# A change to a kernel

A Trainium2 kernel in raw Bass. Each change is traced through the code before it is run; then its result is given, and at the end why.

## The inputs

From the reference program:

~~~python
D_MODEL = 2048
BATCH = 1
SEQ = 512
DEPTH = 1
DEC_BATCH = 8
DEC_SEQ = 8
PAST_LEN = 4096
PAGE_SIZE = 128
N_META = 16
MIX_W = D_MODEL
RET_HEADS = 4
RET_DK = (MIX_W // 2) // RET_HEADS
RET_DV = (MIX_W // 2) // RET_HEADS
RET_CHUNK = 128
RET_THETA = 10000.0
SWA_HD = 64
SWA_HEADS = (MIX_W // 2) // SWA_HD
SWA_KV_HEADS = 2
SWA_GROUP = SWA_HEADS // SWA_KV_HEADS
WINDOW = 128
BUF_LEN = min(WINDOW, PAST_LEN)
ROPE_THETA = 500000.0
ROT_DIM = SWA_HD // 4
FFN_HIDDEN = -(-8 * D_MODEL // (3 * 256)) * 256
ALPHA = (2.0 * DEPTH) ** 0.25
BETA = (8.0 * DEPTH) ** -0.25
LN_EPS = 1e-5
NEG_INF = -1e30
PROJ_SIZES = (RET_HEADS * RET_DK, RET_HEADS * RET_DK, RET_HEADS * RET_DV, RET_HEADS * RET_DV,
              SWA_HEADS * SWA_HD, SWA_KV_HEADS * SWA_HD, SWA_KV_HEADS * SWA_HD)
PROJ_W = sum(PROJ_SIZES)
kernel_name = "hymba_retention_swa_sink_deepnorm_step"
_drawn_inputs = setup_inputs
def setup_inputs(seed: int = 0) -> dict:
    key = jax.random.key(seed)
    ks = jax.random.split(key, 20)
    f32 = jnp.float32
    nrm = lambda k, shape, s: jax.random.normal(k, shape, f32) * s
    return {
        "x_prompt": nrm(ks[0], (BATCH, SEQ, D_MODEL), 1.0),
        "x_sample": nrm(ks[1], (DEC_BATCH, DEC_SEQ, D_MODEL), 1.0),
        "state_ret": nrm(ks[2], (DEPTH, DEC_BATCH, RET_HEADS, RET_DK, RET_DV), 0.5),
        "cache_swa_k": nrm(ks[3], (DEPTH, DEC_BATCH, BUF_LEN, SWA_KV_HEADS, SWA_HD), 1.0),
        "cache_swa_v": nrm(ks[4], (DEPTH, DEC_BATCH, BUF_LEN, SWA_KV_HEADS, SWA_HD), 1.0),
        "meta_tokens": nrm(ks[5], (N_META, D_MODEL), 1.0),
        "ln_emb_g": 1.0 + nrm(ks[6], (D_MODEL,), 0.02),
        "ln_emb_b": nrm(ks[7], (D_MODEL,), 0.02),
        "w_in": nrm(ks[8], (DEPTH, D_MODEL, PROJ_W), D_MODEL ** -0.5),
        "w_out": nrm(ks[9], (DEPTH, MIX_W, D_MODEL), BETA * MIX_W ** -0.5),
        "swa_sinks": nrm(ks[10], (DEPTH, SWA_HEADS), 0.5),
        "ln_mix_g": 1.0 + nrm(ks[11], (DEPTH, D_MODEL), 0.02),
        "ln_mix_b": nrm(ks[12], (DEPTH, D_MODEL), 0.02),
        "w_ffn_gate": nrm(ks[13], (DEPTH, D_MODEL, FFN_HIDDEN), D_MODEL ** -0.5),
        "w_ffn_up": nrm(ks[14], (DEPTH, D_MODEL, FFN_HIDDEN), D_MODEL ** -0.5),
        "w_ffn_down": nrm(ks[15], (DEPTH, FFN_HIDDEN, D_MODEL), BETA * FFN_HIDDEN ** -0.5),
        "ln_ffn_g": 1.0 + nrm(ks[16], (DEPTH, D_MODEL), 0.02),
        "ln_ffn_b": nrm(ks[17], (DEPTH, D_MODEL), 0.02),
    }
def setup_inputs(seed=0):
    import zlib
    import numpy as np
    out = dict(_drawn_inputs(seed))
    spreads = {}
    factors = {'swa_sinks': 8.0,
     'ln_mix_g': 2.794,
     'ln_mix_b': 2.792,
     'ln_ffn_g': 2.906,
     'ln_ffn_b': 2.826}
    for name, (base, spread) in spreads.items():
        noise = np.random.default_rng([zlib.crc32(name.encode()), seed]).standard_normal(out[name].shape)
        drawn = base * np.exp(spread * noise) if base else spread * noise
        out[name] = __import__('jax').numpy.asarray(drawn.astype(out[name].dtype))
    for name, factor in factors.items():
        out[name] = (out[name] * factor).astype(out[name].dtype)
    return out
~~~

## The kernel

This version passes the check below. Parts that the changes do not touch are left out, as marked.

~~~python
from contextlib import ExitStack, contextmanager
import numpy as np
import concourse.bass as bass
from concourse import mybir
F32 = mybir.dt.float32
F32R = mybir.dt.float32r
ALU = mybir.AluOpType
ACT = mybir.ActivationFunctionType
AX_X = mybir.AxisListType.X
P = 128
D = 2048
SEQ, N_META = 512, 16
DEC_B, DEC_T = 8, 8
PAST = 4096
HEADS, DK = 4, 256
HD, WINDOW, ROT = 64, 128, 16
FFN = 5632
LN_EPS = 1e-5
ALPHA = 2.0 ** 0.25
TP = N_META + SEQ
TS = DEC_B * DEC_T
T = TP + TS
NT = T // 2
M0 = N_META
TL = T - M0
NL = TL // 2
KT = D // P
KP = 4
# ... lines 29 to 34 left out
CHUNKS = [(0, N_META)] + [(N_META + 128 * c, 128) for c in range(4)] + [(TP, TS)]
# ... lines 36 to 43 left out
PER_HEAD = 2 + 3 * NO
SAMPLE_STEPS = 12
GB = DEC_B // 2
# ... lines 47 to 52 stand in the diff
DOWN_LOOPS = 4
POOL_ROWS = 6
CACHE_SLOTS = 3
def shape_constants():
# ... lines 57 to 61 left out
    half = ROT // 2
# ... lines 63 to 97 left out
    neg = f(-1e30)
# ... lines 99 to 115 left out
        self.eng, self.sem, self.base, self.n = eng, sem, 0, 0
    def link(self, ins, met=None):
# ... lines 118 to 131 left out
def hymba_step_kernel(nc, I, O):
    with ExitStack() as ctx:
        RB = KT * T * 4
        R0, R1, R2, R3, R4 = (n * RB for n in range(5))
# ... lines 136 to 138 left out
        def at(name, shape, off, dt=F32):
            return nc.alloc_sbuf_tensor_at(name, shape, dt, offset=base + off)
# ... lines 141 to 150 left out
        yb = at("yb", [P, KT, T], R1)[:, :, M0:T]
# ... lines 152 to 159 left out
        small = keep("small", [P, 160])
# ... lines 161 to 215 left out
        ptn = sp("ptn", [TS, 2, P])
        os_ = sp("os_", [P, 8, TS])
        osm = sp("osm", [P, 8, TS])
# ... lines 219 to 228 stand in the diff
        mean = ta("mean", [P, TL])
        T_OFF = ta.off
        ones = ta("ones", [P, P])
        shift = ta("shift", [P, TL])
        acc_s = ta("acc_s", [P, TL])
        acc_q = ta("acc_q", [P, TL])
        msq = at("msq", [P, TL], R0)
        cg = at("cg", [P, 2, TL], R5)
        cu = at("cu", [P, 2, TL], R5 + 2 * TL * 4)
# ... lines 238 to 240 left out
        W_OFF = (END - UNIT) // 32 * 32
        unit_raw = [at("unit_raw0", [P, 2, HK, 2 * P], W_OFF),
                    at("unit_raw1", [P, 2, HK, 2 * P], 4 * OPB)]
        SLOTS_AT = (R2 + 10 * OPB, R1 + RB // 2, R1 + RB // 2 + 2 * SLOT)
        uh = [at(f"uh{i}", [P, HK, P], o, F32R) for i, o in enumerate(SLOTS_AT)]
        ul = [at(f"ul{i}", [P, HK, P], o + SLOT, F32R) for i, o in enumerate(SLOTS_AT)]
        assert 4 * OPB + UNIT <= R1 + RB // 2 and R1 + RB // 2 + 4 * SLOT <= R2
        assert R2 + 10 * OPB + 2 * SLOT <= R4 + 3 * SLOTS * PIECE and T_OFF + 2 * SLOT + 512 <= W_OFF
        DRING = KP * P * SLOTS * 4
        raw_d = at("raw_d", [P, SLOTS, KP, P], W_OFF)
# ... lines 251 to 262 stand in the diff
        h_dram = nc.dram_tensor("h_dram", (D, TL), F32).ap()
        f_dram = nc.dram_tensor("f_dram", (FFN, TL), F32).ap()
        G = ctx.enter_context(nc.psum_tensor("G", [P, 2, 2, 512], F32))
        A = ctx.enter_context(nc.psum_tensor("A", [P, 4, 512], F32))
        def gt(par):
            return G[:, par, :, 0:NT]
        def gl(par):
            return G[:, par, :, 0:NL]
        def halves(ap):
            return ap.rearrange("p (h t) -> p h t", h=2)
        def f32(ap):
            return ap.bitcast(F32)
        def sem(name):
            return ctx.enter_context(nc.semaphore(name))
# ... lines 277 to 280 left out
        g_free = [sem(f"g_free{i}") for i in range(2)]
# ... lines 282 to 285 left out
        piece_used = sem("piece_used")
# ... lines 287 to 371 left out
        var_ready = sem("var_ready")
        dev_ready = sem("dev_ready")
        centred = sem("centred")
# ... lines 375 to 380 stand in the diff
        unit_in = [sem(f"unit_in{i}") for i in range(2)]
        w_sum = sem("w_sum")
        unit_hi = sem("unit_hi")
        unit_lo = sem("unit_lo")
        product_done = sem("product_done")
# ... lines 386 to 389 left out
        f_out = sem("f_out")
# ... lines 391 to 402 left out
        B_SWA = RET_BLOCKS * HEADS
        B_OUT = B_SWA + 10
        B_FFN = B_OUT + KT
        DN = KT // KP
        B_LAST = B_FFN + (GROUPS - 1) * DN
        U_IN = KT // 2
        U_OUT = U_IN + B_OUT // 2
# ... lines 410 to 417 stand in the diff
        TT = [(128 * i, 128) for i in range(4)] + [(SEQ, TS)]
        def ret_cols(h):
            return [V_COL + h * DK, V_COL + 128 + h * DK, K_COL + h * DK, K_COL + 128 + h * DK,
# ... lines 421 to 425 left out
        def wait_apart(eng, s, count, met=vec_ready, n=1):
            if isinstance(count, int):
                eng.wait_ge(s, count)
                return
            count = eng.to_reg(count)
# ... lines 431 to 439 stand in the diff
            def pieces(b, src, col):
                for q in range(SLOTS):
                    wait_apart(sp_, piece_lo, b * 4 + (q + 1), piece_lo, 4)
                    sp_.dma_start(raw[:, q], src[q * 512:(q + 1) * 512, bass.ds(col, P)].rearrange(
                        "(k p) n -> p k n", p=P)).then_inc(raw_in[q], 16)
            def out_pieces(b, i, half):
                for q in range(SLOTS):
                    wait_apart(sp_, piece_lo, b * 4 + (q + 1), piece_lo, 4)
# ... lines 448 to 450 left out
            def down(b, g, rb):
                for q in range(SLOTS):
                    sp_.wait_ge(piece_lo, b * 4 + (q + 1))
                    sp_.dma_start(raw_d[:, q], w_down[bass.ds(g * 512, 512), bass.ds(rb * 512 + q * P, P)].rearrange(
                        "(k p) n -> p k n", p=P)).then_inc(raw_in[q], 16)
# ... lines 456 to 462 stand in the diff
                for z, col in enumerate(ret_cols(h)):
                    pieces(h * RET_BLOCKS + z, w_in, col)
            pieces(B_SWA, w_in, SK_COL)
            pieces(B_SWA + 1, w_in, SV_COL)
            with sp_.Fori(0, 8) as j:
                pieces(j + (B_SWA + 2), w_in, j * P + SQ_COL)
# ... lines 469 to 486 stand in the diff
            with sp_.Fori(1, GROUPS) as g:
                with sp_.Fori(0, DN) as rb_:
                    down(g * DN + (rb_ + B_FFN), g, rb_)
            for tt, (t0, n) in enumerate(TT):
                sp_.wait_ge(y_done, tt + 1)
                dst = O["y_s"].rearrange("b t d -> (b t) d") if tt == 4 else O["y_p"][0, t0:t0 + n, :]
                sp_.dma_start(dst, yo[0:n, tt, :]).then_inc(y_out, 16)
            sp_.wait_ge(y_out, 16 * len(TT))
        @block.tensor
        def _(pe):
            def piece(b, q, par, use, hi, lo, first=False, ks=(0, KP), t0=0):
                nt = NT if t0 == 0 else NL
                if ks[0] == 0:
                    pe.wait_ge(piece_lo, b * 4 + (q + 5))
                    if q == 0 and not first:
                        pe.wait_ge(g_free[par], use)
                if first:
                    pe.wait_ge(x_lo, KP * q + ks[1])
                for k in range(*ks):
                    kk = KP * q + k
                    for w, x, one in ((wh, hi, kk == 0), (wh, lo, False), (wl, hi, False)):
                        for n in range(2):
                            mm = pe.matmul(G[:, par, n, 0:nt], w[:, q, k, :], x[:, kk, t0 + n * nt:t0 + (n + 1) * nt],
# ... lines 510 to 512 left out
            def down(b, gs, use, qs_=range(SLOTS)):
                for q in qs_:
                    pe.wait_ge(piece_lo, b * 4 + (q + 5))
                    pe.wait_ge(g_free[q % 2], use + q // 2)
                    for n in range(2):
                        for k in range(KP):
                            for w, x, one in ((wh_d, fh, k == 0), (wh_d, fl, False), (wl_d, fh, False)):
                                mm = pe.matmul(G[:, q % 2, n, 0:NL], w[:, q, k, :], x[gs][:, k, n * NL:(n + 1) * NL],
                                               start=one, stop=(k == KP - 1 and w is wl_d))
                    mm.then_inc(piece_used, 1)
            def out_piece(b, q, use, half, ks=(0, KP)):
# ... lines 524 to 527 left out
                for k in range(*ks):
                    kk = half * (KT // 2) + q % 2 * KP + k
                    for w, x, one in ((wh, mh, q % 2 == 0 and k == 0), (wh, ml, False), (wl, mh, False)):
                        for n in range(2):
                            mm = pe.matmul(G[:, q // 2, n, 0:NL], w[:, q, k, :], x[:, kk, M0 + n * NL:M0 + (n + 1) * NL],
# ... lines 533 to 539 left out
            for k in range(KT):
                if k >= 2:
                    pe.wait_ge(g_free[k % 2], k // 2)
                for c, n in enumerate(IN_TILES):
                    if k == 0:
                        pe.wait_ge(in_normed, c + 1)
                    bank, col = (k % 2 * 2 + c // 3, c % 3 * 128)
# ... lines 547 to 770 left out
            def cache_logits(b):
# ... lines 772 to 776 left out
                for kv in range(2):
# ... lines 778 to 780 left out
                    mm = pe.matmul(A[r, 1, P:P + TS], q_b, k2[r, kv, TP:T], start=True, stop=True)
# ... lines 782 to 788 left out
            def cache_weigh(b):
                pe.wait_ge(c_kept, b + 1)
                for kv in range(2):
# ... lines 792 to 795 left out
                    mm = pe.matmul(o, v_tok[0:TS, 5, r], ptn[:, b % 2, r], start=False, stop=(b == DEC_B - 1),
# ... lines 797 to 813 left out
            def column_sums(x, bank=0):
                for n in range(2):
                    mm = pe.matmul(A[:, bank + n, 0:NL], ones[:, :], x[:, n * NL:(n + 1) * NL], start=True, stop=True)
                return mm
            pe.wait_ge(osm_lo, 1)
            for q in range(SLOTS):
                out_piece(B_OUT + KT // 2, q, U_OUT2, 1)
                if q == 0:
                    pe.wait_ge(ones_ready, 3)
                    column_sums(yb[:, 0, :]).then_inc(shift_part, 1)
            with pe.Fori(1, KT // 2) as i:
                for q in range(SLOTS):
                    out_piece(i + (B_OUT + KT // 2), q, i + U_OUT2, 1)
            pe.wait_ge(shift_ready, 1)
            pe.wait_ge(sum_done, KT + 1)
# ... lines 829 to 839 stand in the diff
                elif j == 4:
                    pe.wait_ge(part_kept, u * 3 + 2)
                elif j == 6:
                    pe.wait_ge(block_done, u * 4 + 1)
                bank = (G[:, 0, 0, 0:NL], G[:, 0, 1, 0:NL], G[:, 1, 0, 0:NL], G[:, 1, 1, 0:NL]) if par == 0 else \
                    tuple(A[:, i, 0:NL] for i in range(4))
                out = bank[(0, 1, 0, 2, 0, 3, 1)[j]]
                one = j in (0, 1, 3, 5)
                xh_, xl_ = ops_hl[j]
                for k in range(HK):
                    for n, (w, x) in enumerate(((uh, xh_), (uh, xl_), (ul, xh_))):
# ... lines 851 to 864 stand in the diff
                    down(g * DN + (r + B_FFN), gs, (g * DN + r) * 2 + U_FFN)
            pe.wait_ge(block_done, 4 * (UNITS - 1))
            pe.wait_ge(f_lo, KP)
            for r in range(DN):
                down(B_FFN + r, 0, U_FFN + 2 * r)
            with pe.Fori(0, DOWN_LOOPS) as i:
                downs(i * 2 + 1, 1)
                downs(i * 2 + 2, 0)
            pe.wait_ge(f_lo, KP * (GROUPS - 1))
            with pe.Fori(0, DN) as r:
                down(r + (B_LAST - DN), 1, r * 2 + (U_LAST - 2 * DN))
            pe.wait_ge(f_lo, KP * GROUPS)
            pe.wait_ge(block_done, 4 * UNITS)
            def turn_out(rb_, tts=range(len(TT))):
                for par in range(2):
                    pe.wait_ge(g_free[par], U_LAST + 2 * rb_ + 2)
# ... lines 881 to 895 left out
        def _(act):
# ... lines 897 to 909 left out
            for i, n in enumerate(IN_TILES):
# ... lines 911 to 913 left out
                act.activation(xin[0:n, i, :], xin[0:n, i, :], ACT.Identity, bias=small[0:n, in_col(4, i)],
                               scale=small[0:n, in_col(3, i)]).then_inc(in_normed, 1)
# ... lines 916 to 1101 left out
            act.copy(mh[:, 8:16, TP:T], osm[:, :, :]).then_inc(osm_hi, 1)
            def square(r, par, done):
                act.wait_ge(g_free[par], done)
                if not isinstance(r, int) or r >= 2:
                    act.wait_ge(squares_done, r - 1)
                act.activation(ln_t[:, par, :], yb[:, r, :] if isinstance(r, int) else
                               yb[:, bass.ds(r, 1), :].rearrange("p o t -> p (o t)"), ACT.Square).then_inc(squared, 1)
# ... lines 1109 to 1112 left out
            with act.Fori(1, KT // 2 - 1) as i:
                hi(i + (b + 1), 0)
                square(i * 2 - 1, 1, i + U_OUT2)
                hi(i + (b + 1), 1)
# ... lines 1117 to 1125 stand in the diff
            act.activation(rstd[:, :], rstd[:, :], ACT.Sqrt).then_inc(dev_ready, 1)
            k1, k2_ = slice(0, HK), slice(HK, KT)
            t_a, t_b = slice(0, NL), slice(NL, TL)
            def operand_hi(j, src, neg=False):
                if neg:
                    act.activation(ops_hl[j][0][:, :, :], src, ACT.Identity, scale=-1.0).then_inc(op_hi, 1)
                else:
                    act.copy(ops_hl[j][0][:, :, :], src).then_inc(op_hi, 1)
            def weight_hi(u, par, j, slot, sets=None):
                raw_ = unit_raw[par]
                if j == 0:
                    act.wait_ge(unit_in[par], sets)
                if j in (1, 2, 3, 4):
                    act.wait_ge(w_sum, u * 4 + (0, 2, 3, 4, 4)[j])
                src = (raw_[:, 0, :, 0:P], raw_[:, 0, :, P:2 * P], t2[:, :, :], t2[:, :, :], t1[:, :, :],
                       raw_[:, 1, :, 0:P], raw_[:, 1, :, P:2 * P])[j]
                act.copy(uh[slot][:, :, :], src).then_inc(unit_hi, 1)
            def keep_part(par, part):
                bank = G[:, 0, 0, 0:NL] if par == 0 else A[:, 0, 0:NL]
# ... lines 1145 to 1163 stand in the diff
                    weight_hi(u, par, j, slots[j], m * 32 + 32)
# ... lines 1165 to 1207 stand in the diff
                act.copy(fh[gs][:, k, :], f_raw[gs][:, k, :]).then_inc(f_hi, 1)
            def hi_d(b, q):
                hi(b, q, to=wh_d, of=raw_d)
            act.wait_ge(product_done, S_LAST + 2)
            for k in range(KP):
                f_split(0, 0, k)
            act.wait_ge(product_done, UNITS * PROD - 2)
            keep_part(1, 2)
            act.wait_ge(unit_lo, S_LAST)
            for q in range(SLOTS):
                hi_d(B_FFN, q)
            def downs(b0, f_count, gs, q_free):
                with act.Fori(0, DN) as r:
                    act.wait_ge(f_in[gs], f_count)
                    act.wait_ge(piece_used, q_free)
# ... lines 1223 to 1249 left out
        def _(dve):
# ... lines 1251 to 1264 left out
            for i, n in enumerate(IN_TILES):
                dve.wait_ge(x_in[i], 32 if i == 4 else 16)
                for k in range(4):
                    ins = dve.bn_stats(small[0:n, 6 * k:6 * k + 6], xin[0:n, i, 512 * k:512 * (k + 1)])
# ... lines 1269 to 1512 left out
            def complete(b, q, r):
# ... lines 1514 to 1516 left out
                dve.tensor_tensor(y, y, gl(q // 2), ALU.add).then_inc(g_free[q // 2], 1)
# ... lines 1518 to 1520 left out
            dve.tensor_scalar(halves(shift[:, :]), A[:, 0:2, 0:NL], float(KT), None, ALU.mult).then_inc(shift_ready, 1)
# ... lines 1522 to 1526 left out
            with dve.Fori(1, KT // 2 - 1) as i:
                for q in range(SLOTS):
                    lo(i + (b + 1), q)
                    if q % 2:
# ... lines 1531 to 1536 stand in the diff
            dve.wait_ge(var_part, 1)
            dve.scalar_tensor_tensor(out=halves(rstd[:, :]), in0=A[:, 2:4, 0:NL], scalar=LN_EPS, in1=halves(msq[:, :]),
                                     op0=ALU.add, op1=ALU.subtract).then_inc(var_ready, 1)
            dve.wait_ge(dev_ready, 1)
            c.link(dve.reciprocal(rstd[:, :], rstd[:, :]))
# ... lines 1542 to 1555 stand in the diff
            def weight_sum(u, par, n, sets=None):
                raw_ = unit_raw[par]
                a11, a21, a12, a22 = raw_[:, 0, :, 0:P], raw_[:, 0, :, P:], raw_[:, 1, :, 0:P], raw_[:, 1, :, P:]
                if n == 0:
                    dve.wait_ge(unit_in[par], sets)
                    if not isinstance(u, int) or u > 0:
                        dve.wait_ge(unit_lo, u * PROD - 2)
                elif n == 2:
                    dve.wait_ge(w_sum, u * 4 + 1)
                elif n == 3:
                    dve.wait_ge(w_sum, u * 4 + 3)
                    dve.wait_ge(unit_lo, u * PROD + 3)
                out, x, y = ((t1[:, :, :], a21, a22), (a21, a11, a21), (t2[:, :, :], t1[:, :, :], a11),
                             (t2[:, :, :], t2[:, :, :], a12))[n]
                dve.tensor_tensor(out, x, y, ALU.add).then_inc(w_sum, 1)
            def weight_lo(u, par, j, slot):
                raw_ = unit_raw[par]
                src = (raw_[:, 0, :, 0:P], raw_[:, 0, :, P:2 * P], t2[:, :, :], t2[:, :, :], t1[:, :, :],
                       raw_[:, 1, :, 0:P], raw_[:, 1, :, P:2 * P])[j]
                dve.wait_ge(unit_hi, u * PROD + (j + 1))
                dve.tensor_tensor(ul[slot][:, :, :], src, f32(uh[slot][:, :, :]), ALU.subtract).then_inc(unit_lo, 1)
            def block(u, par, n):
                bank = (G[:, 0, 1, 0:NL], G[:, 1, 0, 0:NL], G[:, 1, 1, 0:NL]) if par == 0 else \
                    tuple(A[:, i, 0:NL] for i in (1, 2, 3))
                c_ = (cg, cu)[par]
                c11, c12, c21, c22 = c_[:, 0, t_a], c_[:, 0, t_b], c_[:, 1, t_a], c_[:, 1, t_b]
                if n == 0:
# ... lines 1583 to 1592 stand in the diff
                ins.then_inc(block_done, 1)
            def f_make(u, m):
# ... lines 1595 to 1602 stand in the diff
                    elif j == 5 and next_sets is not None:
                        weight_sum(u + 1, 1 - par, 0, next_sets)
                        weight_sum(u + 1, 1 - par, 1)
# ... lines 1606 to 1612 stand in the diff
                    dve.wait_ge(centred, r + 1)
                    dve.tensor_tensor(ln_t[:, r % 2, :], yb[:, r, :], rstd[:, :], ALU.mult).then_inc(normed, 1)
# ... lines 1615 to 1649 stand in the diff
                def at_step(j):
                    for n in ((0, 1), (2,), (3,), (), (), (), ())[j]:
                        block(u, 1, n)
# ... lines 1653 to 1667 stand in the diff
            lap(LAPS - 1, last=True)
            def lo_d(b, q):
                lo(b, q, to=wl_d, of=raw_d, high=wh_d)
# ... lines 1671 to 1677 stand in the diff
            lo_d(B_FFN, 1)
            last(2)
            lo_d(B_FFN, 2)
            lo_d(B_FFN, 3)
            def f_rest(gs, r, count):
                dve.wait_ge(f_hi, count)
                dve.tensor_tensor(fl[gs][:, bass.ds(r, 1), :], f_raw[gs][:, bass.ds(r, 1), :],
                                  f32(fh[gs][:, bass.ds(r, 1), :]), ALU.subtract).then_inc(f_lo, 1)
            def add(b, q, r):
                dve.wait_ge(piece_used, b * 4 + (q + 1))
# ... lines 1688 to 1709 left out
            def out_stats(rb_, tts=range(len(TT))):
                for tt in tts:
                    n = TT[tt][1]
                    dve.wait_ge(y_kept, rb_ * 5 + tt + 1)
                    ins = dve.bn_stats(ostats[0:n, tt, 6 * rb_:6 * rb_ + 6], yo[0:n, tt, rb_ * 512:(rb_ + 1) * 512])
# ... lines 1715 to 1737 left out
        def _(pool):
# ... lines 1739 to 1865 left out
            def sums(i, par, r, ahead):
# ... lines 1867 to 1873 left out
                pool.tensor_tensor(acc_q[:, :], acc_q[:, :], ln_t[:, par, :], ALU.add).then_inc(squares_done, 1)
# ... lines 1875 to 1883 left out
                sums(KT // 2 - 1, par, KT - 2 + par, False)
            pool.wait_ge(squares_done, KT)
# ... lines 1886 to 1902 stand in the diff
            f_load(0, 0)
            f_load(1, 1)
            for half in range(2):
                pool.wait_ge(h_kept[half], 16 * HK)
# ... lines 1907 to 1913 stand in the diff
            pool.wait_ge(f_out, 16 * PAIRS)
            for g in range(2, GROUPS):
                pool.wait_ge(f_lo, KP * (g - 1))
                f_load(g, g % 2)
            pool.wait_ge(piece_used, 4 * B_LAST)
            for row, name in ((g_row, "ln_ffn_g"), (b_row, "ln_ffn_b")):
                pool.dma_start(row[:, :], I[name].to_broadcast([P, D])).then_inc(gain_in, 16)
# ... lines 1921 to 1928 left out
def kernel(**inputs):
# ... lines 1930 to 1934 left out
    ins = {n: nc.dram_tensor(f"in_{n}", a.shape, F32, kind="ExternalInput").ap() for n, a in arrays.items()}
# ... lines 1936 to 1939 left out
~~~

## The check

Each version is built for the chip and then run in the instruction-level simulator with its race detector on. The run must end, and the outputs must be finite and agree with the reference within bounds. A version can fail by a data race, a semaphore race, a deadlock, NaN or inf, wrong values, a read of memory that it has not written, or a refusal by the build. The simulator fills memory that was never written with NaN and refuses most reads of bytes that still belong to an earlier tile.

## Change 1, to the kernel above

~~~diff
--- before.py
+++ after.py
@@ -47,6 +47,10 @@
 IN_PIECES = (10, 14)
 HK = KT // 2
 PAIRS = HT // 2
+PLAIN = 2
+BLOCKED = PAIRS - PLAIN
+PEEL = 2
+PIECES = HK
 LAP = 3
 PROD = 7
 RING = 3
@@ -219,10 +223,17 @@
         OPB = HK * NL * 4
         UNIT = KT * 2 * P * 4
         SLOT = HK * P * 4
-        def operand(j):
-            off = j * 2 * OPB if j < 2 else R2 + (j - 2) * 2 * OPB
-            return tuple(at(f"{n}{j}", [P, HK, NL], off + i * OPB, F32R) for i, n in enumerate(("oph", "opl")))
-        ops_hl = [operand(j) for j in range(PROD)]
+        PLACE = (2, 1, 0, 5, 6, 4, 3)
+        def place(i):
+            return i * 2 * OPB if i < 2 else R2 + (i - 2) * 2 * OPB
+        ops_hl = [tuple(at(f"{n}{j}", [P, HK, NL], place(PLACE[j]) + i * OPB, F32R) for i, n in enumerate(("oph", "opl")))
+                  for j in range(PROD)]
+        plain_h = [at(f"plain_h{i}", [P, 2, 2 * HK * NL], place(2 + 2 * i), F32R) for i in range(2)]
+        plain_l = [at(f"plain_l{i}", [P, 2, 2 * HK * NL], place(2 + 2 * i) + OPB, F32R) for i in range(2)]
+        praw = at("praw", [P, 4, 2, 2, 2 * P], place(1))
+        PLAIN_AT = (R2 + 10 * OPB, place(6), place(6) + 2 * SLOT)
+        pw_h = [at(f"pw_h{i}", [P, 2, 2, 2 * P], o, F32R) for i, o in enumerate(PLAIN_AT)]
+        pw_l = [at(f"pw_l{i}", [P, 2, 2, 2 * P], o + SLOT, F32R) for i, o in enumerate(PLAIN_AT)]
         ta = Area(R5, END)
         ln_t = ta("ln_t", [P, 2, TL])
         rstd = ta("rstd", [P, TL])
@@ -251,12 +262,11 @@
         wh_d = at("wh_d", [P, SLOTS, KP, P], W_OFF + DRING, F32R)
         wl_d = at("wl_d", [P, SLOTS, KP, P], T_OFF, F32R)
         def flat(name, j, i, dt=F32):
-            off = j * 2 * OPB if j < 2 else R2 + (j - 2) * 2 * OPB
-            return at(name, [P, KP, TL], off + i * OPB, dt)
-        f_raw = [flat("f_raw0", 0, 0), flat("f_raw1", 0, 1)]
+            return at(name, [P, KP, TL], place(j) + i * OPB, dt)
+        f_raw = [flat("f_raw0", 2, 0), flat("f_raw1", 2, 1)]
         fh = [flat("fh0", 1, 0, F32R), flat("fh1", 3, 0, F32R)]
         fl = [flat("fl0", 1, 1, F32R), flat("fl1", 3, 1, F32R)]
-        h_rows = [flat("h_rows0", 2, 0), flat("h_rows1", 2, 1)]
+        h_rows = [flat("h_rows0", 0, 0), flat("h_rows1", 0, 1)]
         YO = R2 + 4 * OPB
         yo = at("yo", [P, 5, D], YO)
         g_row, b_row = at("g_row", [P, D], YO + 5 * D * 4), at("b_row", [P, D], YO + 6 * D * 4)
@@ -375,6 +385,15 @@
         normed = sem("normed")
         h_row = sem("h_row")
         h_kept = [sem(f"h_kept{i}") for i in range(2)]
+        row_hi = sem("row_hi")
+        row_lo = sem("row_lo")
+        plain_in = [sem(f"plain_in{i}") for i in range(4)]
+        plain_hi = sem("plain_hi")
+        plain_lo = sem("plain_lo")
+        plain_used = sem("plain_used")
+        plain_done = sem("plain_done")
+        gate_plain = sem("gate_plain")
+        up_plain = sem("up_plain")
         op_sum = sem("op_sum")
         op_hi = sem("op_hi")
         op_lo = sem("op_lo")
@@ -410,8 +429,8 @@
         U_OUT2 = U_OUT + KT // 2
         U_FFN = U_OUT2 + KT // 2
         U_LAST = U_FFN + (GROUPS - 1) * 2 * DN
-        UNITS = 2 * PAIRS
-        LAPS = (PAIRS - 1) // LAP
+        UNITS = 2 * BLOCKED
+        LAPS = (BLOCKED - PEEL) // LAP
         S_LAST = (UNITS - 1) * PROD
         w_in, w_out = I["w_in"][0], I["w_out"][0]
         w_gate, w_up, w_down = I["w_ffn_gate"][0], I["w_ffn_up"][0], I["w_ffn_down"][0]
@@ -431,9 +450,18 @@
             eng.wait_ge(met, n)
             eng.wait_ge(s, count)
         def lap_unit(i, n, par):
-            return i * (2 * LAP) + (2 * (n + 1) + par)
-        def ring_slot(q):
-            return 0 if q < 6 else q % RING
+            return i * (2 * LAP) + (2 * (n + PEEL) + par)
+        def ring_slot(u, j):
+            return (u * PROD + j + 1) % RING
+        def lap_slots(n, par):
+            return [ring_slot(2 * (n + PEEL) + par, j) for j in range(PROD)]
+        def plain_over(eng, q):
+            if q % PIECES == PIECES - 1:
+                eng.wait_ge(plain_done, (q // PIECES + 1) * 8)
+            else:
+                eng.wait_ge(plain_used, q // PIECES * (PIECES - 1) + q % PIECES + 1)
+        def tb_bank(par, i):
+            return G[:, i // 2, i % 2, 0:NL] if par == 0 else A[:, i, 0:NL]
         block = ctx.enter_context(nc.Block())
         @block.sync
         def _(sp_):
@@ -456,7 +484,7 @@
             def unit(m, par):
                 src = (w_gate, w_up)[par]
                 for kh in range(2):
-                    sp_.dma_start(unit_raw[par][:, kh], src[kh * (D // 2):(kh + 1) * (D // 2), bass.ds(m * (2 * P), 2 * P)]
+                    sp_.dma_start(unit_raw[par][:, kh], src[kh * (D // 2):(kh + 1) * (D // 2), bass.ds((m + PLAIN) * (2 * P), 2 * P)]
                                   .rearrange("(k p) n -> p k n", p=P)).then_inc(unit_in[par], 16)
             sp_.wait_ge(x_in[1], 16)
             with sp_.Fori(0, HEADS) as h:
@@ -469,18 +497,36 @@
             for half in range(2):
                 with sp_.Fori(0, KT // 2) as i:
                     out_pieces(i + (B_OUT + half * (KT // 2)), i, half)
-            sp_.wait_ge(piece_used, B_FFN * 4)
-            unit(0, 0)
-            for r in range(KT):
+            def plain_piece(q):
+                c, p = q // PIECES, q % PIECES
+                for par in range(2):
+                    sp_.dma_start(praw[:, q % 4, par], (w_gate, w_up)[par][p * 256:(p + 1) * 256, c * 256:(c + 1) * 256]
+                                  .rearrange("(k p) n -> p k n", p=P)).then_inc(plain_in[q % 4], 16)
+            def h_store(r):
                 sp_.wait_ge(h_row, r + 1)
                 sp_.dma_start(h_dram[r * P:(r + 1) * P, :], yb[:, r, :]).then_inc(h_kept[r // HK], 16)
-            sp_.wait_ge(op_lo, 5)
+            sp_.wait_ge(piece_used, B_OUT * 4)
+            for q in range(4):
+                plain_piece(q)
+            for r in range(KT):
+                h_store(r)
+                if r % 2:
+                    sp_.wait_ge(plain_lo, r // 2 + 1)
+                    plain_piece(r // 2 + 4)
+            unit(0, 0)
+            for q in range(12, 16):
+                sp_.wait_ge(plain_lo, q - 3)
+                plain_piece(q)
+            sp_.wait_ge(op_lo, 4)
             unit(0, 1)
+            for u in (2, 3):
+                sp_.wait_ge(unit_lo, u * PROD - PROD)
+                unit(1, u % 2)
             with sp_.Fori(0, LAPS) as i:
                 for n in range(LAP):
                     for par in range(2):
                         sp_.wait_ge(unit_lo, lap_unit(i, n, par) * PROD - PROD)
-                        unit(i * LAP + (n + 1), par)
+                        unit(i * LAP + (n + PEEL), par)
             sp_.wait_ge(unit_lo, S_LAST)
             for rb_ in range(DN):
                 down(B_FFN + rb_, 0, rb_)
@@ -829,11 +875,39 @@
             column_sums(acc_s).then_inc(mean_part, 1)
             pe.wait_ge(squares_done, KT)
             column_sums(acc_q, 2).then_inc(var_part, 1)
-            def product(u, par, j, slot, first=False):
+            def plain_pair(c):
+                for r in range(KT):
+                    if r % 2 == 0:
+                        pe.wait_ge(plain_lo, c * PIECES + r // 2 + 1)
+                    if c == 0:
+                        pe.wait_ge(row_lo, r + 1)
+                    s = (c * PIECES + r // 2) % RING
+                    for par in range(2):
+                        for i in range(4):
+                            if r == 0 and c == 0:
+                                if par:
+                                    pe.wait_ge(var_ready, 1)
+                                else:
+                                    pe.wait_ge(g_free[i // 2], U_FFN)
+                            elif r == 0:
+                                pe.wait_ge((gate_plain, up_plain)[par], (c - 1) * 4 + i + 1)
+                            for n, (w, x) in enumerate(((pw_h, plain_h), (pw_h, plain_l), (pw_l, plain_h))):
+                                mm = pe.matmul(tb_bank(par, i), w[s][:, par, r % 2, i // 2 * P:(i // 2 + 1) * P],
+                                               x[r // HK][:, i % 2, r % HK * NL:(r % HK + 1) * NL],
+                                               start=(r == 0 and n == 0), stop=(r == KT - 1 and n == 2))
+                            if r == KT - 1:
+                                mm.then_inc(plain_done, 1)
+                    if r % 2 and r < KT - 1:
+                        mm.then_inc(plain_used, 1)
+            for c_ in range(PLAIN):
+                plain_pair(c_)
+            def product(u, par, j, slot):
                 pe.wait_ge(unit_lo, u * PROD + (j + 1))
-                if first:
-                    pe.wait_ge(op_lo, (1, 4, 4, 4, 5, 6, 7)[j])
-                if j == 0 and not first:
+                if u == 0 and j in (1, 4):
+                    pe.wait_ge(op_lo, (0, 3, 0, 0, 4)[j])
+                if u < 2 and j in (0, 1, 3, 5):
+                    pe.wait_ge((gate_plain, up_plain)[u], (PLAIN - 1) * 4 + (1, 2, 0, 3, 0, 4)[j])
+                if j == 0 and u >= 2:
                     pe.wait_ge(block_done, u * 4 - 4)
                 elif j == 2:
                     pe.wait_ge(part_kept, u * 3 + 1)
@@ -851,14 +925,9 @@
                         mm = pe.matmul(out, w[slot][:, k, :], x[:, k, :], start=(one and k == 0 and n == 0),
                                        stop=(k == HK - 1 and n == 2), skip_group_check=True)
                 mm.then_inc(product_done, 1)
-            for par in range(2):
+            for u in range(UNITS):
                 for j in range(PROD):
-                    product(par, par, j, ring_slot(par * PROD + j), first=(par == 0))
-            with pe.Fori(0, LAPS) as i:
-                for n in range(LAP):
-                    for par in range(2):
-                        for j in range(PROD):
-                            product(lap_unit(i, n, par), par, j, ((2 * (n + 1) + par) * PROD + j) % RING)
+                    product(u, u % 2, j, ring_slot(u, j))
             def downs(g, gs):
                 wait_apart(pe, f_lo, g * KP + KP)
                 with pe.Fori(0, DN) as r:
@@ -1117,9 +1186,18 @@
                 hi(i + (b + 1), 2)
                 square(i * 2, 0, i + (U_OUT2 + 1))
                 hi(i + (b + 1), 3)
+            def plain_round(q):
+                act.wait_ge(plain_in[q % 4], q // 4 * 32 + 32)
+                if q >= RING:
+                    plain_over(act, q - RING)
+                act.copy(pw_h[q % RING][:, :, :, :], praw[:, q % 4]).then_inc(plain_hi, 1)
             square(KT - 3, 1, U_FFN - 1)
+            act.activation(small[:, 159:160], small[:, 158:159], ACT.Sqrt)
             square(KT - 2, 0, U_FFN)
             square(KT - 1, 1, U_FFN)
+            act.wait_ge(piece_used, B_FFN * 4)
+            plain_round(0)
+            plain_round(1)
             act.wait_ge(mean_ready, 1)
             act.activation(msq[:, :], mean[:, :], ACT.Square).then_inc(mean_squared, 1)
             act.wait_ge(var_ready, 1)
@@ -1145,19 +1223,21 @@
                 c_ = (cg, cu)[par]
                 dst = (c_[:, 0, t_a], c_[:, 1, t_a], c_[:, 0, t_b])[part]
                 act.copy(dst, bank).then_inc(part_kept, 1)
-            def unit(u, par, m, slots, last_par, before=None):
-                for j in range(PROD):
-                    if before is None:
+            def unit(u, par, m, slots, last_par, js=range(PROD)):
+                for j in js:
+                    if isinstance(u, int) and u == 0 and j == 2:
+                        act.wait_ge(plain_done, PLAIN * 8)
+                    elif not isinstance(u, int) or u * PROD + j > 2:
                         act.wait_ge(product_done, u * PROD + (j - 2))
-                    else:
-                        before(j)
                     if j == 0 and last_par is not None:
                         keep_part(last_par, 2)
                     elif j == 3:
-                        if par == 0:
+                        if isinstance(u, int) and u == 0:
+                            act.wait_ge(up_plain, PLAIN * 4)
+                        elif par == 0:
                             act.wait_ge(f_ready, m)
                         else:
-                            act.wait_ge(f_out, m * 16)
+                            act.wait_ge(f_out, (m + PLAIN) * 16)
                         keep_part(par, 0)
                     elif j == 5:
                         keep_part(par, 1)
@@ -1165,43 +1245,48 @@
                     if j == 3 and par == 1:
                         act.wait_ge(block_done, u * 4)
                         act.activation(cg[:, :, :], cg[:, :, :], ACT.Silu).then_inc(gate_act, 1)
+            def gate_evict(c):
+                for i in range(4):
+                    act.wait_ge(plain_done, c * 8 + i + 1)
+                    if c:
+                        act.wait_ge(up_plain, c * 4)
+                    act.activation(halves(cg[:, i // 2, :])[:, i % 2, :], tb_bank(0, i), ACT.Silu, scale=-1.0).then_inc(gate_plain, 1)
+            plain_round(2)
+            act.activation(small[:, 159:160], small[:, 158:159], ACT.Silu)
             for r in range(KT):
                 act.wait_ge(normed, r + 1)
                 act.activation(yb[:, r, :], ln_t[:, r % 2, :], ACT.Identity,
                                bias=vec[:, 3, r:r + 1], scale=vec[:, 2, r:r + 1]).then_inc(h_row, 1)
-                if r == HK:
-                    act.wait_ge(h_row, HK)
-                    operand_hi(0, yb[:, k1, t_a], neg=True)
-            act.wait_ge(h_row, KT)
-            weight_hi(0, 0, 0, 0, 32)
-            operand_hi(3, yb[:, k2_, t_b])
+                act.wait_ge(h_row, r + 1)
+                act.activation(plain_h[r // HK][:, :, r % HK * NL:(r % HK + 1) * NL], halves(yb[:, r, :]), ACT.Identity,
+                               scale=-1.0).then_inc(row_hi, 1)
+                if r >= 3 and r % 2:
+                    plain_round(r // 2 + 2)
+            gate_evict(0)
+            plain_round(10)
             act.wait_ge(op_sum, 2)
             operand_hi(2, yb[:, k2_, t_b])
-            act.wait_ge(op_sum, 3)
+            for q in (11, 12, 13):
+                plain_round(q)
+            act.wait_ge(op_sum, 4)
+            plain_over(act, 11)
+            operand_hi(6, yb[:, k2_, t_a])
+            plain_round(14)
+            plain_round(15)
+            act.wait_ge(plain_lo, PLAIN * PIECES)
             operand_hi(1, yb[:, k1, t_a])
-            act.wait_ge(product_done, 1)
-            weight_hi(0, 0, 1, 0)
+            act.wait_ge(op_lo, 2)
+            unit(0, 0, 0, [ring_slot(0, j) for j in range(PROD)], None, (0, 1))
+            plain_over(act, 14)
             operand_hi(4, yb[:, k1, t_b])
-            keep_part(0, 0)
-            act.wait_ge(product_done, 2)
-            weight_hi(0, 0, 2, 0)
-            operand_hi(5, yb[:, k2_, t_a])
-            act.wait_ge(product_done, 3)
-            keep_part(0, 1)
-            weight_hi(0, 0, 3, 0)
-            act.wait_ge(op_sum, 4)
-            operand_hi(6, yb[:, k2_, t_a])
-            for j in (4, 5, 6):
-                act.wait_ge(product_done, j)
-                weight_hi(0, 0, j, 0)
-            act.wait_ge(op_lo, 7)
-            unit(1, 1, 0, [ring_slot(PROD + j) for j in range(PROD)], 0)
+            gate_evict(1)
+            unit(0, 0, 0, [ring_slot(0, j) for j in range(PROD)], None, range(2, PROD))
+            for u in range(1, 2 * PEEL):
+                unit(u, u % 2, u // 2, [ring_slot(u, j) for j in range(PROD)], 1 - u % 2)
             with act.Fori(0, LAPS) as i:
                 for n in range(LAP):
                     for par in range(2):
-                        v = 2 * (n + 1) + par
-                        unit(lap_unit(i, n, par), par, i * LAP + (n + 1), [(v * PROD + j) % RING for j in range(PROD)],
-                             1 - par)
+                        unit(lap_unit(i, n, par), par, i * LAP + (n + PEEL), lap_slots(n, par), 1 - par)
             def f_split(g, gs, k):
                 if k == 0:
                     act.wait_ge(f_in[gs], g // 2 * 16 + 16 if isinstance(g, int) else g)
@@ -1531,6 +1616,11 @@
                         complete(i + b, q, i * 2 + q // 2)
             complete(B_FFN - 1, 1, KT - 2)
             complete(B_FFN - 1, 3, KT - 1)
+            def plain_rest(q):
+                dve.wait_ge(plain_hi, q + 1)
+                dve.tensor_tensor(pw_l[q % RING][:, :, :, :], praw[:, q % 4], f32(pw_h[q % RING][:, :, :, :]), ALU.subtract)\
+                    .then_inc(plain_lo, 1)
+            plain_rest(0)
             dve.wait_ge(mean_part, 1)
             dve.tensor_copy(halves(mean[:, :]), A[:, 0:2, 0:NL]).then_inc(mean_ready, 1)
             dve.wait_ge(mean_squared, 1)
@@ -1542,14 +1632,10 @@
             k1, k2_ = slice(0, HK), slice(HK, KT)
             t_a, t_b = slice(0, NL), slice(NL, TL)
             b11, b12, b21, b22 = yb[:, k1, t_a], yb[:, k1, t_b], yb[:, k2_, t_a], yb[:, k2_, t_b]
-            def operand_lo(j, src, count, neg=False):
+            def operand_lo(j, src, count):
                 dve.wait_ge(op_hi, count)
                 h_, l_ = ops_hl[j]
-                if neg:
-                    dve.scalar_tensor_tensor(out=l_[:, :, :], in0=src, scalar=-1.0, in1=f32(h_[:, :, :]), op0=ALU.mult,
-                                             op1=ALU.subtract).then_inc(op_lo, 1)
-                else:
-                    dve.tensor_tensor(l_[:, :, :], src, f32(h_[:, :, :]), ALU.subtract).then_inc(op_lo, 1)
+                dve.tensor_tensor(l_[:, :, :], src, f32(h_[:, :, :]), ALU.subtract).then_inc(op_lo, 1)
             def operand_sum(out, a, b, count):
                 dve.tensor_tensor(out, a, b, ALU.subtract).then_inc(op_sum, 1)
                 dve.wait_ge(op_sum, count)
@@ -1583,10 +1669,10 @@
                     dve.wait_ge(part_kept, u * 3 + 3)
                     ins = dve.tensor_tensor(c22, c12, bank[0], ALU.add)
                 elif n == 1:
-                    ins = dve.scalar_tensor_tensor(out=c12, in0=c12, scalar=-1.0, in1=bank[1], op0=ALU.mult, op1=ALU.add)
+                    ins = dve.scalar_tensor_tensor(out=c12, in0=c12, scalar=-1.0, in1=bank[1], op0=ALU.mult, op1=ALU.subtract)
                 elif n == 2:
                     dve.wait_ge(product_done, u * PROD + 6)
-                    ins = dve.scalar_tensor_tensor(out=c11, in0=c11, scalar=-1.0, in1=bank[2], op0=ALU.mult, op1=ALU.add)
+                    ins = dve.scalar_tensor_tensor(out=c11, in0=c11, scalar=-1.0, in1=bank[2], op0=ALU.mult, op1=ALU.subtract)
                 else:
                     dve.wait_ge(product_done, u * PROD + 7)
                     ins = dve.tensor_tensor(c21, c21, bank[0], ALU.add)
@@ -1595,8 +1681,8 @@
                 dve.wait_ge(gate_act, m + 1)
                 dve.wait_ge(block_done, u * 4 + 4)
                 dve.tensor_tensor(cu[:, :, :], cg[:, :, :], cu[:, :, :], ALU.mult).then_inc(f_ready, 1)
-            def unit(u, par, slots, before, next_sets):
-                for j in range(PROD):
+            def unit(u, par, slots, before, next_sets, js=range(PROD)):
+                for j in js:
                     weight_lo(u, par, j, slots[j])
                     if j == 2:
                         weight_sum(u, par, 3)
@@ -1606,7 +1692,7 @@
                     elif j == 6 and next_sets is not None:
                         weight_sum(u + 1, 1 - par, 2)
                     before(j)
-            for r in range(KT):
+            def normalize(r):
                 if r >= 2:
                     dve.wait_ge(h_row, r - 1)
                 if r < POOL_ROWS:
@@ -1615,35 +1701,52 @@
                 else:
                     c.link(dve.tensor_tensor(ln_t[:, r % 2, :], yb[:, r, :], mean[:, :], ALU.subtract))
                     dve.tensor_tensor(ln_t[:, r % 2, :], ln_t[:, r % 2, :], rstd[:, :], ALU.mult).then_inc(normed, 1)
-                if r == 11:
-                    operand_lo(0, b11, 1, neg=True)
-            weight_lo(0, 0, 0, 0)
-            dve.wait_ge(h_kept[0], 16 * HK)
-            dve.wait_ge(h_row, KT)
+            def up_evict(c):
+                for i in range(4):
+                    dve.wait_ge(plain_done, c * 8 + 4 + i + 1)
+                    dve.wait_ge(gate_plain, c * 4 + i + 1)
+                    if c:
+                        dve.wait_ge(f_out, c * 16)
+                    dve.scalar_tensor_tensor(out=halves(cu[:, i // 2, :])[:, i % 2, :], in0=tb_bank(1, i), scalar=-1.0,
+                                             in1=halves(cg[:, i // 2, :])[:, i % 2, :], op0=ALU.mult, op1=ALU.mult)\
+                        .then_inc(up_plain, 1)
+            normalize(0)
+            for r in range(KT):
+                if r + 1 < KT:
+                    normalize(r + 1)
+                if r % 2 == 0:
+                    plain_rest(r // 2 + 1)
+                dve.wait_ge(row_hi, r + 1)
+                k = r % HK
+                dve.scalar_tensor_tensor(out=plain_l[r // HK][:, :, k * NL:(k + 1) * NL], in0=halves(yb[:, r, :]), scalar=-1.0,
+                                         in1=f32(plain_h[r // HK][:, :, k * NL:(k + 1) * NL]), op0=ALU.mult, op1=ALU.subtract)\
+                    .then_inc(row_lo, 1)
+            plain_rest(9)
+            for half in range(2):
+                dve.wait_ge(h_kept[half], 16 * HK)
+            dve.wait_ge(row_lo, KT)
             operand_sum(b12, b12, b11, 1)
-            operand_lo(3, b22, 2)
-            dve.wait_ge(h_kept[1], 16 * HK)
+            dve.wait_ge(normed, KT)
+            up_evict(0)
+            plain_rest(10)
             operand_sum(b22, b22, b12, 2)
-            operand_lo(2, b22, 3)
             operand_sum(b11, b11, b22, 3)
-            operand_lo(1, b11, 4)
+            plain_rest(11)
+            operand_sum(b21, b21, b22, 4)
+            operand_lo(2, b22, 1)
+            plain_rest(12)
             weight_sum(0, 0, 0, 32)
             weight_sum(0, 0, 1)
-            weight_lo(0, 0, 1, 0)
+            plain_rest(13)
             weight_sum(0, 0, 2)
-            weight_lo(0, 0, 2, 0)
-            operand_lo(4, b12, 5)
-            weight_sum(0, 0, 3)
-            weight_lo(0, 0, 3, 0)
-            operand_lo(5, b21, 6)
-            operand_sum(b21, b21, b22, 4)
-            weight_lo(0, 0, 4, 0)
-            operand_lo(6, b21, 7)
-            weight_lo(0, 0, 5, 0)
-            weight_sum(1, 1, 0, 32)
-            weight_sum(1, 1, 1)
-            weight_lo(0, 0, 6, 0)
-            weight_sum(1, 1, 2)
+            operand_lo(6, b21, 2)
+            plain_rest(14)
+            plain_rest(15)
+            operand_lo(1, b11, 3)
+            unit(0, 0, [ring_slot(0, j) for j in range(PROD)], lambda j: None, 32, (0, 1))
+            operand_lo(4, b12, 4)
+            up_evict(1)
+            unit(0, 0, [ring_slot(0, j) for j in range(PROD)], lambda j: None, 32, range(2, PROD))
             def after_gate(u):
                 return lambda j: [block(u, 0, n) for n in ((0, 1), (2,), (3,), (), (), (), ())[j]]
             def after_up(u, m):
@@ -1653,15 +1756,15 @@
                     if j == 2:
                         f_make(u, m)
                 return at_step
-            unit(1, 1, [ring_slot(PROD + j) for j in range(PROD)], after_gate(0), 2 * 32)
+            for u in range(1, 2 * PEEL):
+                unit(u, u % 2, [ring_slot(u, j) for j in range(PROD)],
+                     after_gate(u - 1) if u % 2 else after_up(u - 1, u // 2 - 1), (u + 1) // 2 * 32 + 32)
             def lap(i, last=False):
                 for n in range(LAP):
-                    m = i * LAP + (n + 1)
+                    m = i * LAP + (n + PEEL)
                     for par in range(2):
-                        v = 2 * (n + 1) + par
                         u = lap_unit(i, n, par)
-                        unit(u, par, [(v * PROD + j) % RING for j in range(PROD)],
-                             after_gate(u - 1) if par else after_up(u - 1, m - 1),
+                        unit(u, par, lap_slots(n, par), after_gate(u - 1) if par else after_up(u - 1, m - 1),
                              None if last and n == LAP - 1 and par else m * 32 + (32 + 32 * par))
             with dve.Fori(0, LAPS - 1) as i:
                 lap(i)
@@ -1671,7 +1774,7 @@
             for k in range(KP):
                 dve.wait_ge(f_hi, k + 1)
                 dve.tensor_tensor(fl[0][:, k, :], f_raw[0][:, k, :], f32(fh[0][:, k, :]), ALU.subtract).then_inc(f_lo, 1)
-            last = after_up(UNITS - 1, PAIRS - 1)
+            last = after_up(UNITS - 1, BLOCKED - 1)
             last(0)
             lo_d(B_FFN, 0)
             last(1)
@@ -1886,17 +1989,22 @@
             pool.wait_ge(mean_ready, 1)
             for r in range(POOL_ROWS):
                 pool.tensor_tensor(yb[:, r, :], yb[:, r, :], mean[:, :], ALU.subtract).then_inc(centred, 1)
+            def f_save(m):
+                pool.dma_start(f_dram[bass.ds(m * (2 * P), 2 * P), :].rearrange("(n p) t -> p n t", p=P), cu[:, :, :])\
+                    .then_inc(f_out, 16)
             def f_store(m):
                 pool.wait_ge(f_ready, m + 1)
-                pool.dma_start(f_dram[bass.ds(m * (2 * P), 2 * P), :].rearrange("(n p) t -> p n t", p=P), cu[:, :, :])\
-                    .then_inc(f_out, 16)
+                f_save(m + PLAIN)
             def f_load(g, gs):
                 pool.dma_start(f_raw[gs][:, :, :], f_dram[bass.ds(g * 512, 512), :].rearrange("(k p) t -> p k t", p=P))\
                     .then_inc(f_in[gs], 16)
             def h_load(r):
                 pool.dma_start(h_rows[r % 2][:, :, :], h_dram[r * 512:(r + 1) * 512, :].rearrange("(k p) t -> p k t", p=P))\
                     .then_inc(h_in[r % 2], 16)
-            with pool.Fori(0, PAIRS - 1) as m:
+            for m in range(PLAIN):
+                pool.wait_ge(up_plain, m * 4 + 4)
+                f_save(m)
+            with pool.Fori(0, BLOCKED - 1) as m:
                 f_store(m)
             pool.wait_ge(product_done, S_LAST + 1)
             pool.wait_ge(f_out, 16 * (PAIRS - 1))
@@ -1907,7 +2015,7 @@
             pool.wait_ge(product_done, S_LAST + 3)
             h_load(0)
             h_load(1)
-            f_store(PAIRS - 1)
+            f_store(BLOCKED - 1)
             for r in range(2, DN):
                 pool.wait_ge(g_free[1], U_FFN + 2 * (r - 2) + 2)
                 h_load(r)
~~~

### Trace

1. Hunks in order.
- Constants: PLAIN=2, BLOCKED=20, PEEL=2, PIECES=8.
- Operand layout: `PLACE`, `plain_h/l`, `praw`, `pw_h/l`.
- `f_raw` and `h_rows` move.
- Nine semaphores are added.
- UNITS=40, LAPS=6, S_LAST=273; helpers `ring_slot`, `plain_over`, `tb_bank`.
- Sync: offset m+PLAIN, plain pieces, `h_store`, new unit waits.
- PE: `plain_pair`, changed `product` waits, unrolled units.
- Act: plain rounds, two one-column activations, `gate_evict`, operand order.
- DVE: `plain_rest`, signs in `block`, `up_evict`, new order.
- Pool: `f_save` for pairs 0 and 1, counts.

2. Layout. TL=576, NL=288, OPB=9216, SLOT=4096, RB=37888. Places: 0 at 0, 1 at 18432, 2..6 from R2=75776 in steps of 18432. `praw` is 16384 bytes, 18432..34816, inside place 1. `plain_h0` has stride 18432, so token half 0 is place 2 (op0) and half 1 is place 3 (op6). `plain_h1` is place 4 (op5) and place 5 (op3). `pw` slot 0 is R2+92160, the bytes of uh0/ul0; slots 1 and 2 fill 16384 of place 6 (op4). All stay inside earlier extents.

3. Signs. op0, op3 and op5 are never rebuilt; they are the plain tiles, hence -b11, -b22, -b21. op0 was already negated. `block` n=1 and n=2, which read the banks of j=3 and j=5, turn from `op1=ALU.add` to `ALU.subtract`. -c12-(-P3) equals the old -c12+P3. For the plain pairs, `scale=-1.0` in `gate_evict` and `scalar=-1.0` in `up_evict` undo the negation. The algebra holds.

4. Are `pw` and `plain_h` written over wh/wl, mh/ml still in use? Act runs `act.wait_ge(piece_used, B_FFN * 4)` before `plain_round(0)`, and DVE's `plain_rest(0)` waits on `plain_hi`. Closed. `praw` is loaded earlier, after `piece_used` B_OUT*4; which tiles used that part of R0 during the out projection stands in left-out lines.

5. Plain ring, first trips. Two DMAs give `plain_in[0]`=32. Rounds 0..2 fill slots 0..2. Round 3 (act, r=3) waits `plain_used`>=1, given by PE after r=1, which needs `plain_lo` 1 and `row_lo` 2. DVE at r=1 has `normalize(2)` waiting `h_row` 1, so it passes. DVE r=4 needs `plain_hi` 4, from act r=3, which needs `normed` 4, given at DVE r=2. Middle: round 8 at act r=13 needs `plain_used` 6 (PE r=11, `plain_lo` 6, `row_lo` 12); DVE gave piece 5 at r=8. Round 9 needs `plain_used` 7, the last of pair 0. No cycle.

6. praw reuse: sync loads piece r//2+4 after `plain_lo` r//2+1, and 12..15 after 9..12. Each slot's prior lo subtraction has ended, and that waited on hi. Only one generation is in flight per `plain_in[i]`.

7. Second pair. Round 10 needs `plain_over(7)`, so `plain_done` 8. DVE then does sums and `up_evict(0)`; PE c=1 waits `gate_plain` 1..4 and `up_plain` 1..4 per bank. Act waits `op_sum` 2, which follows `plain_rest(10)`. Round 11 needs `plain_used` 8, round 12 needs 9, round 13 needs 10 with `plain_lo` 11; all are supplied. Round 15 needs `plain_used` 12, hence `plain_lo` 13, given by `plain_rest(12)`. DVE's `operand_lo(6, b21, 2)` waits `op_hi` 2, which needs `plain_used` 11, hence `plain_lo` 12, already given. No deadlock.

8. Overlays. op6 overwrites half 1 of `plain_h0`; rows 0..7 of c=1 must be read. `plain_over(11)` is 7+4=11, PE r=7. op1 overwrites `praw` after `plain_lo` 16. op4 overwrites slots 1 and 2 (pieces 13, 14) after `plain_over(14)`=14. uh slot 0 is first written at j=2, after `plain_done` 16. Each closes exactly.

9. yb overlays. uh slots 1 and 2 start at R1+18944, yb row 8; `act.wait_ge(op_lo, 2)` means b22 and b21 are finished. `unit_raw1` covers 36864..53248, rows 0..6; sync waits `op_lo` 4, after b11 and b12. The sums overwrite yb only after both `h_kept`, and `row_lo` 16 implies act's reads. Closed.

10. PSUM. Pair 0 takes G after `g_free` U_FFN and A after `var_ready`, after DVE's mean and variance reads. Products of u=0 and u=1 wait `gate_plain`/`up_plain` 5,6,7,8 for j=0,1,3,5, matching bank order 0,1,2,3. Eight accumulation groups lie in eight banks; the Trainium skill on PSUM says `first_mm` clears only its own bank, so no group disturbs another.

11. cg/cu lie over ln_t, rstd and mean. `gate_evict(0)` follows `h_row` 16 and thereby all ln_t uses. `up_evict(0)` waits `normed` 16. Pair 1 waits `up_plain` 4 for cg and `f_out` 16 for cu. `keep_part(0,0)` waits `up_plain` 8; u=1 waits `f_out` 32. Closed.

12. Steady state. `ring_slot` steps 42 ordinals per lap, 42%3=0, so `lap_slots` repeats. Sync for u=4 waits `unit_lo` 21, the end of u=2. The last unit is m=19, column pair 21. DVE's `next_sets` for u=3 is 96, three loads of 32. `f_ready` totals 20 and `f_out` 22=PAIRS.

13. Tail. f_raw now lies on op0, loaded after S_LAST+1; h_rows on op2 after S_LAST+3; fh0 on op1 after S_LAST+2. What of fh1, still place 3, which is now op6, read by the last product S_LAST+7? Act's printed guard is `product_done` UNITS*PROD-2=278, which does not cover 280. The last printed gate is `act.wait_ge(piece_used, q_free)` in `downs`; any count that the down projection gives lies past all PE products, but the argument and the order inside stand in left-out lines. Possible race, not shown.

14. `act.activation(small[:, 159:160], small[:, 158:159], ACT.Sqrt)` and the Silu one read column 158. Its writer is not among the printed lines; column 159 is read by no printed line. Their evident purpose is to bring the table in early: the Trainium skill on ScalarE says a switch of function set costs a table load. Undecided.

15. Weighing. Every printed chain closes with exact counts, including the two-pair prologue, the overlays and the laps. The riskiest new access is the op1/op4/op6 overwrite of tiles still being read, closed by `plain_lo` 16, `plain_over(14)` and `plain_over(11)`. Residual doubts are fh1 over op6, the early `praw` load and column 158. The forecast is a pass; the leading alternative is a race.

Verdict before the run: it passes the check (chance of passing: 64 in 100).

### Result

The version read memory that it had not written, or went out of bounds.

~~~text
RuntimeError: Attempt to read data for sbuf tensor oph0_110 (id: 68) accessed memory that's potentially conflicting with
  - plain_h0_124 (line 144, 
~~~

## Trying a fix

The message, cut after `(line 144,`, says that a read named by tensor `oph0_110` (id 68) met bytes held by `plain_h0_124`. `PLACE[0]` is 2, so `oph0` and half 0 of `plain_h0` both start at `place(2)`. Act fills those bytes through `plain_h[0]`; the change removed `operand_hi(0, ...)`, so nothing writes `oph0`. After both plain pairs, `product` with j=0 reads `ops_hl[0]`. Step 3 counts the reuse as sound, but the simulator ties bytes to the writing tensor. The same slip waits in op5 at place 4 and op3 at place 5, halves 0 and 1 of `plain_h1`, and in all three `opl` tiles. Ops 1, 2, 4 and 6 are written through their own names. The repair has to let the three reused operands read through the tensors that were written; views supply this without a copy or a rewrite.

~~~diff
--- before.py
+++ after.py
@@ -231,4 +231,7 @@
         plain_h = [at(f"plain_h{i}", [P, 2, 2 * HK * NL], place(2 + 2 * i), F32R) for i in range(2)]
         plain_l = [at(f"plain_l{i}", [P, 2, 2 * HK * NL], place(2 + 2 * i) + OPB, F32R) for i in range(2)]
+        for j_, half_, side_ in ((0, 0, 0), (5, 1, 0), (3, 1, 1)):
+            ops_hl[j_] = tuple(x_[half_][:, side_, 0:HK * NL].rearrange("p (k t) -> p k t", k=HK)
+                               for x_ in (plain_h, plain_l))
         praw = at("praw", [P, 4, 2, 2, 2 * P], place(1))
         PLAIN_AT = (R2 + 10 * OPB, place(6), place(6) + 2 * SLOT)
~~~

Each view has the old [P, HK, NL] shape, start address and steps, so only the tensor that the read names changes. No wait, byte or value moves. The write of op6 over half 1 of `plain_h0` touches none of the bytes kept for op0. The main remaining risk is what the early stop hid, above all `fh1` over op6, whose printed guard of 278 does not cover product 280. A pass is a little more likely than not. Chance of passing: 57 in 100.

The patched version passed the check.

The run confirms that reads through views of `plain_h` and `plain_l` satisfy the check; all three views are read in it. It does not show singly that op5 and op3 would have been refused without theirs, since the first run stopped at op0, and the patched version was not run on a chip. The patch only quiets the check: the same bytes are read under the same waits. It gives up no overlap and no part of the change. The replaced `oph` and `opl` allocations remain, unused. The run reported nothing on `fh1`.

## Why change 1 failed

The deciding rule comes from the stated check and its message: bytes last written under one tensor may not, in most reads, be read under another, even at an equal address. Before the change, `operand_hi` and `operand_lo` wrote every operand under the name that `product` read.

By the code only the checker objects: an instruction would read the intended values, ordered by PE's `row_lo` waits.

The trace in hindsight. Step 3 went wrong: "op0, op3 and op5 are never rebuilt; they are the plain tiles". It noticed that the bytes were filled under another name and took equal addresses as enough. A search for a printed writer of each operand under its own name would have shown the failure. Step 8 tested overlays only for order of overwriting, where op1, op4 and op6 are each rewritten under their own names.

The counts in steps 2, 5, 7 and 8 hold on recounting. Step 1 miscounts, with no bearing on the failure: nine semaphore names are added, but `plain_in` is a list of four, so twelve semaphores are.

The doubts of steps 4, 13 and 14 (early `praw` load, `fh1` over op6, column 158) concern lines that the patch leaves alone, and the patched version ran them without a report.

To carry over. When a change reuses data in place by overlaying a second allocation on the same offset, check for each moved read that the bytes were last written through the same tensor or a view of it, because this simulator tracks ownership by tensor as well as by address.
